# A change to a kernel

A Trainium2 kernel in Tile. Each change is traced through the code before it is run; then its result is given, and at the end why.

## The inputs

From the reference program:

~~~python
D_MODEL = 2048
BATCH = 1
SEQ = 256
DEPTH = 1
EPS = 1e-6
N_BRANCH = 3
BRANCH_WIDTH = D_MODEL // 4
SGU_GROUPS = 8
SGU_GROUP_DIM = BRANCH_WIDTH // SGU_GROUPS
SGU_CHUNK = 128
MOBA_HEADS = 8
MOBA_HEAD_DIM = BRANCH_WIDTH // MOBA_HEADS
MOBA_BLOCK = 256
MOBA_TOPK = 3
MOBA_QBLOCK = 64
POOL_WINDOWS = (2, 4, 8, 16)
POOL_GROUPS = 4
POOL_GROUP_DIM = BRANCH_WIDTH // POOL_GROUPS
IN_SPLIT_POINTS = tuple(BRANCH_WIDTH * i for i in range(1, 7))
IN_WIDTH = 6 * BRANCH_WIDTH + N_BRANCH * D_MODEL
D_FF = 11 * D_MODEL // 4
CONV_WIDTH = 3
N_MOD = 6
kernel_name = "hybrid_sgu_moba_pool_block"
_first_inputs = setup_inputs
_narrow_inputs = setup_inputs
~~~

The reference program's inputs, by name, type and shape:

~~~text
x: float32 [1, 256, 2048]
c: float32 [1, 2048]
g_pre_mix: float32 [1, 2048]
g_post_mix: float32 [1, 2048]
g_pre_ffn: float32 [1, 2048]
g_post_ffn: float32 [1, 2048]
w_ada: float32 [1, 2048, 12288]
b_ada: float32 [1, 12288]
w_in: float32 [1, 2048, 9216]
b_in: float32 [1, 9216]
sgu_norm_g: float32 [1, 512]
sgu_w: float32 [1, 8, 128, 128]
sgu_b: float32 [1, 8, 128]
pool_w: float32 [1, 4, 128, 128]
pool_scale: float32 [1, 512]
w_sgu_out: float32 [1, 512, 2048]
w_moba_out: float32 [1, 512, 2048]
w_pool_out: float32 [1, 512, 2048]
w_out: float32 [1, 2048, 2048]
w_up: float32 [1, 2048, 11264]
w_conv: float32 [1, 3, 11264]
b_conv: float32 [1, 11264]
w_down: float32 [1, 5632, 2048]
~~~

## The kernel

This version passes the check below. Parts that the changes do not touch are left out, as marked.

~~~python
from collections import deque
from contextlib import ExitStack
import concourse.bass as bass
import concourse.tile as tile
from concourse import mybir
from concourse.masks import make_identity
from concourse._compat import with_exitstack
F32 = mybir.dt.float32
F32R = mybir.dt.float32r
AF = mybir.ActivationFunctionType
ALU = mybir.AluOpType
AX = mybir.AxisListType
P = 128
T = 256
D = 2048
KT = D // P
BW = 512
NH = 8
HD = 64
DFF = 11 * D // 4
NJ = DFF // BW
EPS = 1e-6
P4_BUFS = 25
RAW_BUFS = 4
HL_BUFS = 6
LOAD_AHEAD = 4
SPLIT_AHEAD = 2
SPLITS = (2, 2, 4, 4, 4)
GATES_PRE = (0,)
FF_SPLIT = 3
FF_ENDS = (8, 16)
ADA2 = ((4, 0), (3, 0), (4, 1), (3, 1), (2, 0), (2, 1), (2, 2), (2, 3))
ADA_LATE = ((4, 2), (3, 2), (4, 3), (3, 3))
ADA_LATE_PE = ()
ADA1_DVE = ((1,4),(1,8),(1,12))
ADA2_PE = ()
ADA2_CUTS = (0, 6)
@with_exitstack
def kernel_body(
    ctx: ExitStack, tc: tile.TileContext,
    x, c, g_pre_mix, g_post_mix, g_pre_ffn, g_post_ffn, w_ada, b_ada, w_in, b_in,
    sgu_norm_g, sgu_w, sgu_b, pool_w, pool_scale, w_sgu_out, w_moba_out, w_pool_out,
    w_out, w_up, w_conv, b_conv, w_down, out,
):
    nc = tc.nc
    x, out = x[0], out[0]
    w_ada, w_in, w_out, w_up, w_down = w_ada[0], w_in[0], w_out[0], w_up[0], w_down[0]
    w_branch = (w_sgu_out[0], w_moba_out[0], w_pool_out[0])
    cp = ctx.enter_context(tc.tile_pool(name="cp", bufs=1))
    pp4 = ctx.enter_context(tc.tile_pool(name="p4", bufs=P4_BUFS))
    raws = ctx.enter_context(tc.tile_pool(name="raws", bufs=RAW_BUFS))
    hls = ctx.enter_context(tc.tile_pool(name="hls", bufs=HL_BUFS))
    accs = ctx.enter_context(tc.tile_pool(name="accs", bufs=4))
    ps_acc = ctx.enter_context(tc.tile_pool(name="ps_acc", bufs=3, space=bass.MemoryType.PSUM))
    ps_misc = ctx.enter_context(tc.tile_pool(name="ps_misc", bufs=2, space=bass.MemoryType.PSUM))
    def p4(name, shape=(4, 256), dt=F32):
        return pp4.tile([P, *shape], dt, name=name, tag="p4")
    def acc_ps(name):
        return ps_acc.tile([P, 4, 256], F32, name=name, tag="acc")
    def misc_ps(name):
        return ps_misc.tile([P, 512], F32, name=name, tag="misc")
    def row512(name):
        return accs.tile([P, 512], F32, name=name, tag="row")
    def ldma(dst, src):
        tc.keep_in_program_order(nc.sync.dma_start(dst, src))
    def bcast(src, off, n):
        return bass.AP(tensor=src.tensor, offset=src.offset + off, ap=[[0, P], [1, n]])
    def rows(src, off, n):
        return bass.AP(tensor=src.tensor, offset=src.offset + off, ap=[[P, n], [1, P]])
    crow = cp.tile([16, P], F32, name="crow")
    nc.sync.dma_start(crow, rows(c, 0, 16))
    eps = cp.tile([P, 1], F32, name="eps")
    nc.vector.memset(eps, EPS)
    warm = cp.tile([P, 1], F32, name="warm")
    nc.scalar.activation(warm, eps, AF.Silu)
    xq = {}
    def load_x(q, late_):
        xq[q] = p4(f"x{q}", (2, 512))
        (ldma if late_ else nc.sync.dma_start)(xq[q], x[:, q * 512:(q + 1) * 512].rearrange("(a p) n -> p a n", p=P))
    for q in range(4):
        load_x(q, False)
    t1 = cp.tile([108, P], F32, name="t1")
    t2 = cp.tile([96, P], F32, name="t2")
    nc.scalar.dma_start(t2, rows(b_ada, 0, 96))
    nc.scalar.dma_start(t1[0:16], rows(g_pre_mix, 0, 16))
    nc.scalar.dma_start(t1[16:32], rows(g_pre_ffn, 0, 16))
    nc.scalar.dma_start(t1[32:104], rows(b_in, 0, 72))
    nc.scalar.dma_start(t1[104:108], rows(pool_scale, 0, 4))
    ident = cp.tile([P, P], F32, name="ident")
    make_identity(nc, ident)
    ones = cp.tile([P, P], F32, name="ones")
    nc.vector.memset(ones, 1.0)
    inv32 = cp.tile([P, 1], F32, name="inv32")
    nc.vector.memset(inv32, 1.0 / 32.0)
    crow_s = cp.tile([16, P], F32, name="crow_s")
    nc.scalar.activation(crow_s, crow, AF.Silu)
    cond = cp.tile([P, 16], F32, name="cond")
    pt = misc_ps("pt_c")
    nc.tensor.transpose(pt[:, :16], crow_s, ident[:16, :16])
    nc.vector.tensor_copy(cond, pt[:, :16])
    condrep = cp.tile([P, 16, 32], F32, name="condrep")
    nc.vector.tensor_copy(condrep, cond[:, :, None].to_broadcast([P, 16, 32]))
    cols = cp.tile([P, 108], F32, name="cols")
    bada = cp.tile([P, 96], F32, name="bada")
    gpm, gpf, bin_c, psc = cols[:, 0:16], cols[:, 16:32], cols[:, 32:104], cols[:, 104:108]
    bq = cp.tile([P, 4], F32, name="bq")
    def load_cols():
        pt = misc_ps("pt_t1")
        nc.tensor.transpose(pt[:, :108], t1, ident[:108, :108])
        nc.vector.tensor_copy(cols, pt[:, :108])
        pt = misc_ps("pt_t2")
        nc.tensor.transpose(pt[:, :96], t2, ident[:96, :96])
        nc.vector.tensor_copy(bada, pt[:, :96])
        nc.vector.tensor_scalar(bq, bin_c[:, 8:12], 0.125, None, op0=ALU.mult)
    rcnt = cp.tile([P, 4, 16], F32, name="rcnt")
    nc.gpsimd.iota(rcnt, pattern=[[0, 4], [1, 16]], base=1, channel_multiplier=0,
                   allow_small_or_imprecise_dtypes=True)
    for gi in range(4):
        nc.vector.tensor_scalar(rcnt[:, gi], rcnt[:, gi], float(2 ** (gi + 1)), None, op0=ALU.min)
    nc.vector.reciprocal(rcnt, rcnt)
    s1 = cp.tile([P, 16], F32, name="s1")
    sh1 = cp.tile([P, 16], F32, name="sh1")
    s2 = cp.tile([P, 16], F32, name="s2")
    sh2 = cp.tile([P, 16], F32, name="sh2")
    late = {}
    def load_mix_params():
        late["bvb"] = bvb = p4("bvb", (2, 512))
        ldma(bvb[:, 0], bcast(b_in, 512, 512))
        ldma(bvb[:, 1], bcast(b_in, 2048, 512))
        t = p4("mixc", (8, 128))
        late["poolw"], late["bsb"] = t[:, 0:4], t[:, 4:8]
        ldma(t[:, 0:4], pool_w[0].rearrange("g c d -> c g d"))
        for half in range(2):
            ldma(t[half * 64:half * 64 + 64, 4:8],
                 bass.AP(tensor=sgu_b.tensor, offset=sgu_b.offset + half * 128,
                         ap=[[0, 64], [256, 4], [1, 128]]))
        t = p4("mixd", (1024,))
        late["sng"], late["dist"] = t[:, 0:512], t[:, 512:896]
        ldma(t[:, 0:512], bcast(sgu_norm_g, 0, 512))
        dist = late["dist"]
        for d, base, n in ((dist[:, 0:128], 0, 128), (dist[:, 128:384], 128, 256)):
            nc.gpsimd.iota(d, pattern=[[-1, n]], base=base, channel_multiplier=1,
                           allow_small_or_imprecise_dtypes=True)
            nc.gpsimd.affine_select(out=d, in_=d, pattern=[[-1, n]], compare_op=ALU.is_ge,
                                    fill=1.0e30, base=base, channel_multiplier=1)
    cv = cp.tile([P, 4, 88], F32, name="cv")
    def load_conv_params():
        for i in range(4):
            t3 = row512(f"t3_{i}")
            src = rows(w_conv, i * 2 * DFF, 88) if i < 3 else rows(b_conv, 0, 88)
            ldma(t3[:88, :128], src)
            late["t3", i] = t3
    def conv_param_cols():
        pt = misc_ps("pt_t3")
        for i in range(4):
            nc.tensor.transpose(pt[:, i * 88:i * 88 + 88], late["t3", i][:88, :128], ident[:88, :88])
        nc.vector.tensor_copy(cv, pt[:, :352].rearrange("p (a b) -> p a b", a=4))
    def rstd_from_sums(r, ss, tt):
        v = r[:, tt:tt + 1]
        nc.vector.tensor_reduce(v, ss[:, tt], axis=AX.X, op=ALU.add)
        nc.scalar.activation(v, v, AF.Sqrt, bias=eps, scale=1.0 / D)
        nc.vector.reciprocal(v, v)
    def sum_squares(src, ss, q, tt):
        junk = row512("junk")
        nc.scalar.activation(junk, src, AF.Square, accum_out=ss[:, tt, q:q + 1])
    def diag_of(d, r, tt):
        nc.vector.tensor_scalar(d[:, tt], ident, r[:, tt:tt + 1], None, op0=ALU.mult)
    def load_sqrt(after):
        nc.scalar.activation(warm, after, AF.Sqrt, bias=eps, scale=0.0)
    def scaled_transpose(xq, d, name):
        pt = acc_ps(name)
        for a in range(4):
            for tt in range(2):
                nc.tensor.matmul(pt[:, a, tt * 128:tt * 128 + 128],
                                 xq[:, tt, a * 128:(a + 1) * 128], d[:, tt], start=True, stop=True)
        return pt
    def split_act(dst_h, dst_l, src):
        nc.scalar.activation(dst_h, src, AF.Copy)
        nc.vector.tensor_tensor(dst_l, src, dst_h.bitcast(F32), op=ALU.subtract)
    def mm_b(ps, w, act, first, last):
        n = len(w)
        for i, (wh, wl) in enumerate(w):
            xh, xl = act(i)
            for nb in range(4):
                s = slice(nb * 128, nb * 128 + 128)
                st = first and i == 0 and nb % 2 == 0
                sp = last and i == n - 1
                nc.tensor.matmul(ps[:, nb], wh[:, s], xh, start=st, stop=False, skip_group_check=True)
                nc.tensor.matmul(ps[:, nb], wh[:, s], xl, start=False, stop=False, skip_group_check=True)
                nc.tensor.matmul(ps[:, nb], wl[:, s], xh, start=False, stop=sp, skip_group_check=True)
    def mm_a(ps, w, act, first, last, tts=(0, 1)):
        n = len(w)
        psv = ps.rearrange("p (a b) t -> p a (b t)", a=2)
        for i, (wh, wl) in enumerate(w):
# ... lines 195 to 202 left out
    items = []
    side = deque()
    pending = []
    def w_item(src, k0, nk, c0, *uses):
        w = 512 * len(uses)
        items.append(dict(kind="w", src=src[k0 * P:(k0 + nk) * P, c0:c0 + w], nk=nk, w=w, use=uses))
    def load(it):
        raw = raws.tile([P, 2048], F32, name="raw", tag="raw")
        v = raw[:, :it["nk"] * it["w"]].rearrange("p (k n) -> p k n", n=it["w"])
        nc.sync.dma_start(v, it["src"].rearrange("(k p) n -> p k n", p=P))
        it["raw"] = v
    def prep(it):
        if it["kind"] == "w":
            it["hl"] = []
            for u in range(it["w"] // 512):
                cs = slice(u * 512, u * 512 + 512)
                hl = []
                for k in range(0, it["nk"], 2):
                    n = min(2, it["nk"] - k)
                    h = hls.tile([P, 2, 512], F32R, name="wh", tag="wh")
                    l = hls.tile([P, 2, 512], F32R, name="wl", tag="wl")
                    nc.scalar.activation(h[:, :n], it["raw"][:, k:k + n, cs], AF.Copy)
                    nc.vector.tensor_tensor(l[:, :n], it["raw"][:, k:k + n, cs], h[:, :n].bitcast(F32),
                                            op=ALU.subtract)
                    hl += [(h[:, a], l[:, a]) for a in range(n)]
                it["hl"].append(hl)
        elif it["kind"] == "adad":
            it["use"](it["raw"])
    def fin_col(src, scale, sec, kt0, n):
        ps = misc_ps("fin")
        for i in range(n):
# ... lines 234 to 236 left out
        if sec in (1, 4):
# ... lines 238 to 241 left out
        else:
            d = (sh1 if sec == 0 else sh2)[:, kt0:kt0 + n]
            nc.vector.tensor_tensor(d, ps[:, :n], b, op=ALU.add)
    def ada_pe(sec, kt0, n):
        w = n * P
        kc = 16
        while kc * w > 2048:
            kc //= 2
        st = {}
        res = []
        for k0 in range(0, 16, kc):
            def use(raw, k0=k0):
                if k0 == 0:
                    st["ps"] = misc_ps("gemv")
                for kk in range(kc):
                    k = k0 + kk
                    q = k % 4
                    nc.tensor.matmul(st["ps"][q * 32:q * 32 + 32, :w], condrep[:, k], raw[:, kk],
                                     start=k < 4, stop=k >= 12)
                if k0 + kc == 16:
                    r = row512("grow")
                    nc.scalar.activation(r[:, :w], st["ps"][:, :w], AF.Copy)
                    fin_col(r, inv32, sec, kt0, n)
            c0 = sec * D + kt0 * P
            res.append(dict(kind="adap", src=w_ada[k0 * P:(k0 + kc) * P, c0:c0 + w], nk=kc, w=w, use=use))
        return res
    gtg = {}
    def ada_dve(sec, kt0, n):
        w = n * P
        kc = 16
        while kc * w > 2048:
            kc //= 2
        st = {}
        res = []
        row = sec in (2, 5)
        for k0 in range(0, 16, kc):
            def use(raw, k0=k0):
                if k0 == 0:
                    st["a"], st["b"] = row512("acca"), row512("accb")
                    if row:
                        nc.vector.memset(st["a"], 0.0)
                        off = sec * D + kt0 * P
                        ldma(st["a"][0:1], bass.AP(
                            tensor=b_ada.tensor, offset=b_ada.offset + off, ap=[[0, 1], [1, 512]]))
                for kk in range(kc):
                    k = k0 + kk
                    a = st["b" if k % 2 == 0 else "a"][:, :w]
                    sc = cond[:, k:k + 1]
                    if k == 0 or (k == 1 and not row):
                        nc.vector.tensor_scalar(a, raw[:, kk], sc, None, op0=ALU.mult)
                    else:
                        nc.vector.scalar_tensor_tensor(a, raw[:, kk], sc, a, op0=ALU.mult, op1=ALU.add)
                if k0 + kc == 16:
                    a = st["a"]
                    nc.vector.tensor_tensor(a[:, :w], a[:, :w], st["b"][:, :w], op=ALU.add)
                    def fin():
                        if row:
                            ps = misc_ps("gtrow")
                            nc.tensor.matmul(ps, ones, a, start=True, stop=True)
                            cb = kt0 // 4
                            g = gtg[sec, cb // 2][:, cb % 2]
                            nc.vector.tensor_tensor(g, ps, g, op=ALU.mult)
                        else:
                            fin_col(a, ones[:, 0:1], sec, kt0, n)
                    st["fin"] = fin
            c0 = sec * D + kt0 * P
            res.append(dict(kind="adad", src=w_ada[k0 * P:(k0 + kc) * P, c0:c0 + w], nk=kc, w=w, use=use,
                            fin=(lambda: st["fin"]()) if k0 + kc == 16 else None))
        return res
    def load_gtg(sec):
        src = g_post_mix if sec == 2 else g_post_ffn
        for h in range(2):
            t = cp.tile([P, 2, 512], F32, name=f"gtg{sec}_{h}", tag=f"gtg{h}")
            ldma(t, bcast(src, h * 1024, 1024))
            gtg[sec, h] = t
    ss1 = cp.tile([P, 2, 4], F32, name="ss1")
    xn = {}
    r1 = cp.tile([P, 2], F32, name="r1")
    d1 = cp.tile([P, 2, P], F32, name="d1", tag="diag")
    def x_stats():
        for tt in range(2):
            for q in range(4):
                sum_squares(xq[q][:, tt], ss1, q, tt)
            rstd_from_sums(r1, ss1, tt)
            diag_of(d1, r1, tt)
    def x_transpose(q):
        pt = scaled_transpose(xq[q], d1, "ptx")
        xn[q] = p4(f"xn{q}")
        nc.vector.tensor_copy(xn[q], pt)
        del xq[q]
    hh, hl = {}, {}
    def make_h(kt0, n):
        q, o = kt0 // 4, kt0 % 4
        if o == 0:
            hh[q], hl[q] = p4(f"hh{q}", dt=F32R), p4(f"hl{q}", dt=F32R)
        v = xn[q][:, o:o + n]
        for i in range(n):
            k = kt0 + i
            nc.vector.tensor_scalar(v[:, i], v[:, i], s1[:, k:k + 1], sh1[:, k:k + 1],
                                    op0=ALU.mult, op1=ALU.add)
        split_act(hh[q][:, o:o + n], hl[q][:, o:o + n], v)
    def h_of(kt0):
        return lambda i: (hh[(kt0 + i) // 4][:, (kt0 + i) % 4], hl[(kt0 + i) // 4][:, (kt0 + i) % 4])
    part = {}
    gate = {}
    def bias4(dst, src, func, col0, scale=1.0, bias=None):
        for nb in range(4):
            b = bin_c[:, col0 + nb:col0 + nb + 1] if bias is None else bias[:, nb:nb + 1]
            nc.scalar.activation(dst[:, nb], src[:, nb], func, bias=b, scale=scale)
    def v2(t):
        return t.rearrange("p (a b) t -> p a (b t)", a=2)
    def fin_block(name):
        p = part[name]
        if name == "u":
            bias4(p, p, AF.Gelu_apprx_tanh, 0)
        elif name == "v":
            nc.vector.tensor_tensor(v2(p), v2(p), late["bvb"][:, 0:1].to_broadcast([P, 2, 512]), op=ALU.add)
            nc.scalar.activation(p, p, AF.Gelu_apprx_tanh)
        elif name == "q":
            bias4(p, p, AF.Identity, 8, scale=0.125, bias=bq)
        elif name == "k":
            bias4(p, p, AF.Identity, 12)
        elif name == "a":
            nc.vector.tensor_tensor(v2(p), v2(p), late["bvb"][:, 1:2].to_broadcast([P, 2, 512]), op=ALU.add)
        elif name == "z":
            bias4(p, p, AF.Identity, 20)
    def gate_name(b, j):
        return f"g{b}{j}"
    def block_cols(name):
        if name[0] == "g":
            return 3072 + int(name[1]) * D + int(name[2]) * 512
        return 512 * "uvqkaz".index(name)
    cur = {}
    def block_use(name, kt0, nk, final, full):
        first = full and kt0 == 0 or not full
        def use(hl_):
            if first:
                cur[name] = acc_ps("ps_" + name)
            ps = cur[name]
            last = final if full else True
            (mm_a if name in "va" else mm_b)(ps, hl_, h_of(kt0), first, last)
            if not last:
                return
            def evac():
                if full:
                    g = gate[name] = p4(name)
                    b, j = int(name[1]), int(name[2])
                    bias4(g, ps, AF.Sigmoid, 24 + b * 16 + j * 4)
                    if name == "g23":
                        load_sqrt(g[:, 3, 0:1])
                    return
                if kt0 == 0:
                    part[name] = p4("part_" + name)
                    nc.scalar.activation(part[name], ps, AF.Copy)
                else:
                    nc.vector.tensor_tensor(part[name], part[name], ps, op=ALU.add)
                if final and name[0] != "g":
                    fin_block(name)
                elif final:
                    gate[name] = part[name]
            pending.append(evac)
        return use
    def block_items(names, kt0, nk, final, full):
        m = max(1, 4 // nk)
        while names:
            g = [names[0]]
            while len(g) < min(m, len(names)) and block_cols(names[len(g)]) == block_cols(g[0]) + 512 * len(g):
                g.append(names[len(g)])
            w_item(w_in, kt0, nk, block_cols(g[0]), *[block_use(x_, kt0, nk, final, full) for x_ in g])
            names = names[len(g):]
    def presplit_sigmoids(names):
        def f():
            for name in names:
                b, j = int(name[1]), int(name[2])
                bias4(gate[name], gate[name], AF.Sigmoid, 24 + b * 16 + j * 4)
        return f
    yh, yl = {}, {}
    def y_tiles(b):
        yh[b], yl[b] = p4(f"yh{b}", dt=F32R), p4(f"yl{b}", dt=F32R)
    sg = {}
    def sgu_w_load():
        sg["w"] = p4("sguw", (8, 128))
        ldma(sg["w"], sgu_w[0].rearrange("g t s -> t g s"))
        nc.gpsimd.affine_select(out=sg["w"], in_=sg["w"], pattern=[[0, 8], [-1, 128]],
                                compare_op=ALU.is_ge, fill=0.0, base=0, channel_multiplier=1)
    def sgu_wT():
        sg["wT"] = p4("sguwT", (8, 128))
        for h in range(2):
            pt = misc_ps("pt_w")
            for g in range(4):
                nc.tensor.transpose(pt[:, g * 128:g * 128 + 128], sg["w"][:, h * 4 + g], ident)
            nc.vector.tensor_copy(sg["wT"][:, h * 4:h * 4 + 4].rearrange("p a b -> p (a b)"), pt)
    def sgu_ln():
        gv = v2(part["v"])
        st = cp.tile([P, 2, 6], F32, name="bnst")
        mv = cp.tile([P, 2, 2], F32, name="bnmv")
        for tt in range(2):
            nc.vector.bn_stats(st[:, tt], gv[:, tt])
            nc.vector.bn_aggr(mv[:, tt], st[:, tt])
        rs = cp.tile([P, 2], F32, name="bnrs")
        nc.scalar.activation(rs, mv[:, :, 1], AF.Sqrt, bias=eps)
        nc.vector.reciprocal(rs, rs)
        nm = cp.tile([P, 2], F32, name="bnnm")
        for tt in range(2):
            nc.vector.scalar_tensor_tensor(nm[:, tt:tt + 1], mv[:, tt, 0:1], -1.0, rs[:, tt:tt + 1],
                                           op0=ALU.mult, op1=ALU.mult)
            nc.scalar.activation(gv[:, tt], gv[:, tt], AF.Identity, bias=nm[:, tt:tt + 1],
                                 scale=rs[:, tt:tt + 1])
        nc.vector.tensor_tensor(gv, gv, late["sng"][:, None, :].to_broadcast([P, 2, 512]), op=ALU.mult)
    def sgu_mix():
        vn = v2(part["v"])
        ps = acc_ps("sgu_ps")
        for cch in range(2):
            for g in range(8):
                o = (g % 2) * 64
                nc.tensor.matmul(ps[o:o + 64, g // 2, cch * 128:cch * 128 + 128],
                                 vn[:, cch, g * 64:g * 64 + 64], sg["wT"][:, g],
                                 start=True, stop=True)
        sg["ps"] = ps
    def sgu_fin():
        m = p4("sgu_m")
        for cch in range(2):
            s = slice(cch * 128, cch * 128 + 128)
            nc.vector.tensor_tensor(m[:, :, s], sg["ps"][:, :, s], late["bsb"], op=ALU.add)
        nc.vector.tensor_tensor(m, m, part["u"], op=ALU.mult)
        y_tiles(0)
        split_act(yh[0], yl[0], m)
        del part["u"], part["v"]
    pl = {}
    def pool_sums():
        z = part["z"]
        a, b = p4("pool_a"), p4("pool_b")
        src, bufs = z, (a, b)
        pl["w"] = []
        for lev in range(4):
            k = 1 << lev
            dst = bufs[lev % 2]
            nc.vector.tensor_tensor(dst[:, lev:, k:], src[:, lev:, k:], src[:, lev:, :-k], op=ALU.add)
            nc.scalar.activation(dst[:, lev:, :k], src[:, lev:, :k], AF.Copy)
            pl["w"].append(dst[:, lev])
            src = dst
        pl["p"] = b
    def pool_means():
        z = part["z"]
        hd = cp.tile([P, 4, 16], F32, name="pool_head")
        for gi in range(4):
            w = pl["w"][gi]
            nc.vector.tensor_tensor(hd[:, gi], w[:, :16], rcnt[:, gi], op=ALU.mult)
            nc.vector.scalar_tensor_tensor(w, w, 0.5 ** (gi + 1), z[:, gi], op0=ALU.mult, op1=ALU.subtract)
            nc.vector.tensor_tensor(w[:, :16], hd[:, gi], z[:, gi, :16], op=ALU.subtract)
    def pool_mm():
        ps = pl["ps"] = acc_ps("pool_ps")
        for gi in range(4):
            nc.tensor.matmul(ps[:, gi], late["poolw"][:, gi], pl["w"][gi], start=True, stop=True)
    def pool_fin():
        y = p4("pool_y")
        for gi in range(4):
            nc.vector.tensor_scalar(y[:, gi], pl["ps"][:, gi], psc[:, gi:gi + 1], None, op0=ALU.mult)
        y_tiles(2)
        split_act(yh[2], yl[2], y)
        del part["z"]
        pl.clear()
    at = {}
    def at_alloc():
        at["s1"] = [p4(f"s1_{g}") for g in range(2)]
        at["s0"] = p4("s0", (8, 128))
    def qk_of(h):
        o = (h % 2) * 64
        return part["q"][o:o + 64, h // 2], part["k"][o:o + 64, h // 2]
    def slope(h):
        return -(2.0 ** -(h + 1))
    def at_s1(g):
        ps = [misc_ps(f"at_s1_{par}") for par in range(2)]
        for i in range(2):
            for par in range(2):
                q, k = qk_of(g * 4 + i * 2 + par)
                nc.tensor.matmul(ps[par][:, i * 256:i * 256 + 256], q[:, 128:256], k, start=True, stop=True)
        for par in range(2):
            for i in range(2):
                h = i * 2 + par
                nc.vector.scalar_tensor_tensor(at["s1"][g][:, h], late["dist"][:, 128:384], slope(g * 4 + h),
                                               ps[par][:, i * 256:i * 256 + 256], op0=ALU.mult, op1=ALU.add)
    def at_s0():
        ps = [misc_ps(f"at_s0_{par}") for par in range(2)]
# ... lines 526 to 535 left out
    at_mx = cp.tile([P, 16], F32, name="at_mx")
    at_sm = cp.tile([P, 16], F32, name="at_sm")
    def at_max():
        for g in range(2):
            nc.vector.tensor_reduce(at_mx[:, g * 4:g * 4 + 4], at["s1"][g], axis=AX.X, op=ALU.max)
        nc.vector.tensor_reduce(at_mx[:, 8:16], at["s0"], axis=AX.X, op=ALU.max)
        nc.vector.tensor_scalar(at_mx, at_mx, -1.0, None, op0=ALU.mult)
    def at_exp(lo, hi):
        for i in range(lo, hi):
            t = at["s1"][i // 4][:, i % 4] if i < 8 else at["s0"][:, i - 8]
            nc.scalar.activation(t, t, AF.Exp, bias=at_mx[:, i:i + 1], accum_out=at_sm[:, i:i + 1])
    def at_norm():
        nc.vector.reciprocal(at_sm, at_sm)
        for i in range(16):
            t = at["s1"][i // 4][:, i % 4] if i < 8 else at["s0"][:, i - 8]
            nc.scalar.activation(t, t, AF.Copy, scale=at_sm[:, i:i + 1])
    def at_pt_alloc():
        at["pt0"] = [p4(f"pt0_{g}") for g in range(2)]
        at["pt1"] = p4("pt1", (8, 128))
    def at_pt0(h0):
        pt = misc_ps("at_pt0")
        for i in range(2):
            h = h0 + i
            nc.tensor.transpose(pt[:, i * 256:i * 256 + 128], at["s0"][:, h], ident)
            nc.tensor.transpose(pt[:, i * 256 + 128:i * 256 + 256], at["s1"][h // 4][:, h % 4, 0:128], ident)
        nc.scalar.activation(at["pt0"][h0 // 4][:, h0 % 4:h0 % 4 + 2].rearrange("p a b -> p (a b)"),
                             pt, AF.Copy)
    def at_pt1(h0):
        pt = misc_ps("at_pt1")
        for i in range(4):
            h = h0 + i
            nc.tensor.transpose(pt[:, i * 128:i * 128 + 128], at["s1"][h // 4][:, h % 4, 128:256], ident)
        nc.scalar.activation(at["pt1"][:, h0:h0 + 4].rearrange("p a b -> p (a b)"), pt, AF.Copy)
    def at_pv(h0):
        va = v2(part["a"])
        if h0 == 0:
            y_tiles(1)
        ps = misc_ps("at_pv")
# ... lines 574 to 581 left out
        nb = h0 // 2
        split_act(yh[1][:, nb:nb + 2].rearrange("p a b -> p (a b)"),
                  yl[1][:, nb:nb + 2].rearrange("p a b -> p (a b)"), ps)
    def at_done():
        at.clear()
        del part["q"], part["k"], part["a"]
    mh, ml = {}, {}
    def branch_item(b, j):
        def use(w):
            ps = acc_ps("ps_br")
            mm_b(ps, w, lambda i: (yh[b][:, i], yl[b][:, i]), True, True)
            def evac():
                g = gate[gate_name(b, j)]
                nc.vector.tensor_tensor(g, g, ps, op=ALU.mult)
                if b:
                    g0 = gate[gate_name(0, j)]
                    nc.vector.tensor_tensor(g0, g0, g, op=ALU.add)
                    del gate[gate_name(b, j)]
                if b == 2:
                    mh[j], ml[j] = p4(f"mh{j}", dt=F32R), p4(f"ml{j}", dt=F32R)
                    split_act(mh[j], ml[j], g0)
                    del gate[gate_name(0, j)]
            pending.append(evac)
        w_item(w_branch[b], 0, 4, j * 512, use)
    ss2 = cp.tile([P, 2, 4], F32, name="ss2")
    ss3 = cp.tile([P, 2, 4], F32, name="ss3")
    ss4 = cp.tile([P, 2, 4], F32, name="ss4")
    yg = {}
    x2 = {}
    r2 = cp.tile([P, 2], F32, name="r2")
    r3 = cp.tile([P, 2], F32, name="r3")
    r4 = cp.tile([P, 2], F32, name="r4")
    def out_evac(ps, n, tt):
        if tt == 0:
            yg[n] = p4(f"yg{n}", (2, 512))
        sum_squares(v2(ps)[:, tt], ss2, n, tt)
        nc.vector.tensor_tensor(yg[n][:, tt], v2(ps)[:, tt], gtg[2, n // 2][:, n % 2], op=ALU.mult)
    def out_item(n, kc):
        def act(k):
            return lambda i: (mh[k][:, i], ml[k][:, i])
        def use(w):
            if kc == 0:
                cur["o"] = acc_ps("ps_out")
            ps = cur["o"]
            if n < 3 or kc < 2:
                mm_a(ps, w, act(kc), kc == 0, kc == 3)
                if kc == 3:
                    pending.append(lambda: [out_evac(ps, n, tt) for tt in range(2)])
            elif kc == 2:
                cur["w"] = w
            else:
                for tt in range(2):
                    mm_a(ps, cur["w"], act(2), False, False, (tt,))
                    mm_a(ps, w, act(3), False, True, (tt,))
                    with tc.high_priority():
                        out_evac(ps, n, tt)
                        residual(tt)
        w_item(w_out, kc * 4, 4, n * 512, use)
    def residual(tt):
        rstd_from_sums(r2, ss2, tt)
        for n in range(4):
            x2[n] = xq[n]
            nc.vector.scalar_tensor_tensor(x2[n][:, tt], yg[n][:, tt], r2[:, tt:tt + 1], x2[n][:, tt],
                                           op0=ALU.mult, op1=ALU.add)
            sum_squares(x2[n][:, tt], ss3, n, tt)
        rstd_from_sums(r3, ss3, tt)
        if tt == 0:
            late["d2"] = cp.tile([P, 2, P], F32, name="d2", tag="diag")
        diag_of(late["d2"], r3, tt)
    def make_h2(q):
        hh[q], hl[q] = p4(f"h2h{q}", dt=F32R), p4(f"h2l{q}", dt=F32R)
# ... lines 653 to 672 left out
    upart = {}
    def conv(key, src, nb):
        j, half = key
        if nb == 0:
# ... lines 677 to 691 left out
        else:
# ... lines 693 to 696 left out
            del zc[key]
    def up_item(j, half, kt0, lo, hi):
        key = (j, half)
        def use(w):
            if kt0 == lo:
                cur[key] = acc_ps("ps_up")
            ps = cur[key]
            end = kt0 + 4 == hi
            mm_b(ps, w, h_of(kt0), kt0 == lo, end)
            if not end:
                return
            if (lo, hi) != (0, KT):
                def evac():
                    if lo == 0:
                        upart[key] = p4("upart")
                        nc.scalar.activation(upart[key], ps, AF.Copy)
                    else:
                        nc.vector.tensor_tensor(upart[key], upart[key], ps, op=ALU.add)
                pending.append(evac)
            if hi == KT:
                def src():
                    return upart[key] if key in upart else ps
                def last():
                    conv(key, src(), 3)
                    upart.pop(key, None)
                pending.append(lambda: side.extend([
                    [lambda: conv(key, src(), 0), lambda: conv(key, src(), 1)],
                    [lambda: conv(key, src(), 2), last]]))
        w_item(w_up, kt0, 4, half * DFF + j * 512, use)
    def down_item(j, n):
        last = j == NJ - 1
        def act(i):
            return ah[j][:, i], al[j][:, i]
        def evac(ps, tt):
            y = y2[n][:, tt]
            nc.vector.tensor_tensor(y, y, v2(ps)[:, tt], op=ALU.add)
            sum_squares(y, ss4, n, tt)
            nc.vector.tensor_tensor(y, y, gtg[5, n // 2][:, n % 2], op=ALU.mult)
        def use(w):
            ps = acc_ps("ps_dn")
            if last and n:
                cur["dn", n] = (ps, w, evac)
                if n == 3:
                    for tt in range(2):
                        for m in range(1, 4):
                            ps_, w_, evac_ = cur["dn", m]
                            mm_a(ps_, w_, act, True, True, (tt,))
                            with tc.high_priority():
                                evac_(ps_, tt)
                        with tc.high_priority():
                            finish(tt)
                return
            mm_a(ps, w, act, True, True)
            def flush_():
                if j == 0:
                    y2[n] = p4(f"y2_{n}", (2, 512))
                    nc.scalar.activation(y2[n], v2(ps), AF.Copy)
                elif last:
                    evac(ps, 0)
                    evac(ps, 1)
                else:
                    nc.vector.tensor_tensor(y2[n], y2[n], v2(ps), op=ALU.add)
                if n == 3:
                    del ah[j], al[j]
            pending.append(flush_)
        w_item(w_down, j * 4, 4, n * 512, use)
    def finish(tt):
        rstd_from_sums(r4, ss4, tt)
        for n in range(4):
            nc.vector.scalar_tensor_tensor(x2[n][:, tt], y2[n][:, tt], r4[:, tt:tt + 1], x2[n][:, tt],
                                           op0=ALU.mult, op1=ALU.add)
            (nc.sync if n % 2 else nc.scalar).dma_start(
                out[tt * P:(tt + 1) * P, n * 512:(n + 1) * 512], x2[n][:, tt])
    def call(fn):
        items.append(dict(kind="call", use=fn))
    def mix(a, b):
        global_n = len(a)
        res, bi = [], 0
        for i, it in enumerate(a):
            res.append(it)
            want = (i + 1) * len(b) // global_n
            res += b[bi:want]
            bi = want
        return res + b[bi:]
    def take_items(fn):
        n = len(items)
        fn()
        res = items[n:]
        del items[n:]
        return res
    pre = list("uvqkaz") + [gate_name(b, j) for b in range(3) for j in GATES_PRE]
    starts = [sum(SPLITS[:i]) for i in range(len(SPLITS))]
    ada2 = []
    for i, (sec, cb) in enumerate(ADA2):
        ada2 += ada_pe(sec, cb * 4, 4) if i in ADA2_PE else ada_dve(sec, cb * 4, 4)
    def ada1(sec, kt0, n):
        return (ada_dve if (sec, kt0) in ADA1_DVE else ada_pe)(sec, kt0, n)
    call(load_cols)
    call(x_stats)
    items += ada_pe(1, 0, SPLITS[0])
    call(lambda: x_transpose(0))
    items += ada_pe(0, 0, SPLITS[0])
    call(lambda: make_h(0, SPLITS[0]))
    for q in range(1, 4):
        call(lambda q=q: side.append([lambda: x_transpose(q)]))
    for i, n in enumerate(SPLITS):
        final = i == len(SPLITS) - 1
        def blocks(names):
            block_items(names, starts[i], n, final, False)
        if not final:
            k2, n2 = starts[i + 1], SPLITS[i + 1]
            extra = []
            if i == len(SPLITS) - 2:
                extra = ada2[:ADA2_CUTS[0]]
                del ada2[:ADA2_CUTS[0]]
            items += mix(take_items(lambda: blocks(pre)), sum([ada1(sec, k2, n2) for sec in (1, 0)], []) + extra)
            call(lambda k2=k2, n2=n2: make_h(k2, n2))
            if i == 1:
                call(lambda: load_gtg(2))
            if i == 2:
                call(load_mix_params)
                call(sgu_w_load)
        else:
            pos = len(items)
            blocks(pre[:6])
            call(lambda: side.extend([
                [sgu_wT], [sgu_ln, pool_sums], [sgu_mix, at_alloc], [sgu_fin, lambda: at_s1(0)],
                [lambda: at_s1(1)], [at_s0], [pool_means], [at_max, lambda: at_exp(0, 16), pool_mm],
                [pool_fin, at_norm], [at_pt_alloc, lambda: at_pt0(0), lambda: at_pt0(2)],
                [lambda: at_pt0(4), lambda: at_pt0(6)], [lambda: at_pt1(0), lambda: at_pt1(4)],
                [lambda: at_pv(0)], [lambda: at_pv(4)], [at_done],
                [presplit_sigmoids([gate_name(b, j) for j in GATES_PRE for b in range(3)])],
            ]))
            blocks(pre[6:])
            n1 = ADA2_CUTS[1]
            items[pos:] = mix(items[pos:], ada2[:n1])
            del ada2[:n1]
    rest = [j for j in range(4) if j not in GATES_PRE]
    def gate_full(j):
        for b in range(3):
            for kc in range(4):
                block_items([gate_name(b, j)], kc * 4, 4, kc == 3, True)
    def phase_mix():
        for j in rest[:-1]:
            gate_full(j)
        for j in list(GATES_PRE) + rest[:-1]:
            for b in range(3):
                branch_item(b, j)
        gate_full(rest[-1])
        for b in range(3):
            branch_item(b, rest[-1])
    main = take_items(phase_mix)
    wo = take_items(lambda: [out_item(n, kc) for n in range(4) for kc in range(4)])
    main = main + wo
    merged = mix(main[:-3], ada2)
    pos = next(i for i, it in enumerate(merged) if it is wo[0])
    merged.insert(pos, dict(kind="call", use=lambda: (load_conv_params(), [load_x(q, True) for q in range(4)])))
    merged.insert(pos + 4, dict(kind="call", use=conv_param_cols))
    items += merged + main[-3:]
    call("flush")
    call(yg.clear)
    def up_block(j, lo=0, hi=KT):
        for half in range(2):
            for kt0 in range(lo, hi, 4):
                up_item(j, half, kt0, lo, hi)
    def down_block(j):
        for n in range(4):
            down_item(j, n)
    def h2_part(lo, hi):
        with tc.high_priority():
            for q in range(lo // 4, hi // 4):
                make_h2(q)
    late_ada = list(ADA_LATE)
    lo = 0
    for i, hi in enumerate(FF_ENDS):
        call(lambda lo=lo, hi=hi: h2_part(lo, hi))
        nxt = FF_ENDS[i + 1] if i + 1 < len(FF_ENDS) else KT
        now = [x_ for x_ in late_ada if x_[1] * 4 < nxt]
        late_ada = [x_ for x_ in late_ada if x_ not in now]
        adas = sum([(ada_pe if x_ in ADA_LATE_PE else ada_dve)(x_[0], x_[1] * 4, 4) for x_ in now], [])
        def some():
            for j in range(FF_SPLIT):
                up_block(j, lo, hi)
        blocks_ = take_items(some)
        items += mix(blocks_, adas)
        lo = hi
    def ffn():
        for j in range(FF_SPLIT - 1):
            down_block(j)
        for j in range(FF_SPLIT, NJ):
            up_block(j)
            down_block(j - 1)
        down_block(NJ - 1)
    ada3 = sum([ada_dve(5, cb * 4, 4) for cb in range(4)], [])
    call(lambda: load_gtg(5))
    ff = take_items(ffn)
    items += mix(ff[:64], ada3) + ff[64:]
    call("flush")
    stream = [it for it in items if it["kind"] != "call"]
    state = {"l": 0, "p": 0, "u": 0}
    def flush():
        for f in pending:
            f()
        pending.clear()
    for it in items:
        if it["kind"] == "call":
            if it["use"] == "flush":
                flush()
                while side:
                    for f in side.popleft():
                        f()
            else:
                it["use"]()
            continue
        u = state["u"]
        while state["l"] < min(len(stream), u + LOAD_AHEAD + 1):
            load(stream[state["l"]])
            state["l"] += 1
        while state["p"] < min(len(stream), u + SPLIT_AHEAD + 1):
            prep(stream[state["p"]])
            state["p"] += 1
        flush()
        if it["kind"] == "w":
            for f, hl_ in zip(it["use"], it["hl"]):
                f(hl_)
        elif it["kind"] == "adap":
            it["use"](it["raw"])
        elif it["fin"]:
            it["fin"]()
        it.pop("hl", None)
        it.pop("raw", None)
        state["u"] += 1
        if it["kind"] == "w" and side:
            for f in side.popleft():
                f()
_INS = ['x', 'c', 'g_pre_mix', 'g_post_mix', 'g_pre_ffn', 'g_post_ffn', 'w_ada', 'b_ada', 'w_in', 'b_in',
        'sgu_norm_g', 'sgu_w', 'sgu_b', 'pool_w', 'pool_scale', 'w_sgu_out', 'w_moba_out', 'w_pool_out',
        'w_out', 'w_up', 'w_conv', 'b_conv', 'w_down']
_OUTS = [((1, 256, 2048), 'float32')]
def kernel(**inputs):
# ... lines 937 to 940 left out
    from concourse.bass_utils import run_bass_kernel_spmd as _run
    nc = _bacc.Bacc("TRN2", target_bir_lowering=False, num_devices=1)
    arrays, args = {}, []
    for name in _INS:
        a = _np.ascontiguousarray(inputs[name])
        arrays[f"in_{name}_dram"] = a
        args.append(nc.dram_tensor(f"in_{name}_dram", a.shape, _mybir.dt.from_np(a.dtype), kind="ExternalInput").ap())
    for i, (shape, dtype) in enumerate(_OUTS):
        dt = _mybir.dt.from_np(_np.dtype(dtype))
        args.append(nc.dram_tensor(f"out_{i}_dram", shape, dt, kind="ExternalOutput").ap())
# ... lines 951 to 956 left out
~~~

## The check

Each version is built for the chip and then run in the instruction-level simulator with its race detector on. The run must end, and the outputs must be finite and agree with the reference within bounds. A version can fail by a data race, a semaphore race, a deadlock, NaN or inf, wrong values, a read of memory that it has not written, or a refusal by the build. The simulator fills memory that was never written with NaN and refuses most reads of bytes that still belong to an earlier tile. Tile gives a tile its slot at its first write; tiles of one tag take their slots in the order in which the code first writes them, while other ready work may be reordered; a deadlock over slots is found when the kernel is built. The race detector takes semaphore waits and drains, with what follows from them, as order. Queue order serves between TensorE's matmuls and transposes, except in the row-tile case below; on another engine it does not order a compute instruction's write after an earlier compute instruction's read, whatever the distance. It also counts as data races, when nothing orders them, two engines on one PSUM bank and 32-partition quadrant, reads included; two matmuls from different row tiles of one tiling mode into one bank and quadrant; and two Pool instructions in which different Q7 cores both read or both write the same 16 partitions, the cores being counted from each operand's start partition. A wait on an engine's compute instruction covers its earlier compute instructions. Most reads of SBUF or PSUM bytes last written under another tensor's name are refused, padding included.

## Change 1, to the kernel above

~~~diff
--- before.py
+++ after.py
@@ -24,17 +24,19 @@
 RAW_BUFS = 4
 HL_BUFS = 6
 LOAD_AHEAD = 4
-SPLIT_AHEAD = 2
-SPLITS = (2, 2, 4, 4, 4)
-GATES_PRE = (0,)
+SPLIT_AHEAD = 3
+SPLITS = (2, 4, 6, 4)
+GATES_PRE = (0, 1)
 FF_SPLIT = 3
 FF_ENDS = (8, 16)
 ADA2 = ((4, 0), (3, 0), (4, 1), (3, 1), (2, 0), (2, 1), (2, 2), (2, 3))
 ADA_LATE = ((4, 2), (3, 2), (4, 3), (3, 3))
-ADA_LATE_PE = ()
-ADA1_DVE = ((1,4),(1,8),(1,12))
+ADA_LATE_PE = ((4, 2),)
+LEAD = 3
+LATE_SKIP = 0
+ADA1_DVE = ((0, 2), (0, 3), (1, 2), (1, 3))
 ADA2_PE = ()
-ADA2_CUTS = (0, 6)
+ADA2_CUTS = (0, 0)
 @with_exitstack
 def kernel_body(
     ctx: ExitStack, tc: tile.TileContext,
@@ -79,13 +81,14 @@
         (ldma if late_ else nc.sync.dma_start)(xq[q], x[:, q * 512:(q + 1) * 512].rearrange("(a p) n -> p a n", p=P))
     for q in range(4):
         load_x(q, False)
-    t1 = cp.tile([108, P], F32, name="t1")
+    t1 = cp.tile([112, P], F32, name="t1")
     t2 = cp.tile([96, P], F32, name="t2")
     nc.scalar.dma_start(t2, rows(b_ada, 0, 96))
     nc.scalar.dma_start(t1[0:16], rows(g_pre_mix, 0, 16))
     nc.scalar.dma_start(t1[16:32], rows(g_pre_ffn, 0, 16))
     nc.scalar.dma_start(t1[32:104], rows(b_in, 0, 72))
     nc.scalar.dma_start(t1[104:108], rows(pool_scale, 0, 4))
+    nc.scalar.dma_start(t1[108:112], rows(sgu_norm_g, 0, 4))
     ident = cp.tile([P, P], F32, name="ident")
     make_identity(nc, ident)
     ones = cp.tile([P, P], F32, name="ones")
@@ -100,14 +103,15 @@
     nc.vector.tensor_copy(cond, pt[:, :16])
     condrep = cp.tile([P, 16, 32], F32, name="condrep")
     nc.vector.tensor_copy(condrep, cond[:, :, None].to_broadcast([P, 16, 32]))
-    cols = cp.tile([P, 108], F32, name="cols")
+    cols = cp.tile([P, 112], F32, name="cols")
     bada = cp.tile([P, 96], F32, name="bada")
     gpm, gpf, bin_c, psc = cols[:, 0:16], cols[:, 16:32], cols[:, 32:104], cols[:, 104:108]
+    sng = cols[:, 108:112]
     bq = cp.tile([P, 4], F32, name="bq")
     def load_cols():
         pt = misc_ps("pt_t1")
-        nc.tensor.transpose(pt[:, :108], t1, ident[:108, :108])
-        nc.vector.tensor_copy(cols, pt[:, :108])
+        nc.tensor.transpose(pt[:, :112], t1, ident[:112, :112])
+        nc.vector.tensor_copy(cols, pt[:, :112])
         pt = misc_ps("pt_t2")
         nc.tensor.transpose(pt[:, :96], t2, ident[:96, :96])
         nc.vector.tensor_copy(bada, pt[:, :96])
@@ -134,9 +138,8 @@
             ldma(t[half * 64:half * 64 + 64, 4:8],
                  bass.AP(tensor=sgu_b.tensor, offset=sgu_b.offset + half * 128,
                          ap=[[0, 64], [256, 4], [1, 128]]))
-        t = p4("mixd", (1024,))
-        late["sng"], late["dist"] = t[:, 0:512], t[:, 512:896]
-        ldma(t[:, 0:512], bcast(sgu_norm_g, 0, 512))
+        t = p4("mixd", (384,))
+        late["dist"] = t
         dist = late["dist"]
         for d, base, n in ((dist[:, 0:128], 0, 128), (dist[:, 128:384], 128, 256)):
             nc.gpsimd.iota(d, pattern=[[-1, n]], base=base, channel_multiplier=1,
@@ -327,19 +330,22 @@
     def x_transpose(q):
         pt = scaled_transpose(xq[q], d1, "ptx")
         xn[q] = p4(f"xn{q}")
-        nc.vector.tensor_copy(xn[q], pt)
+        nc.scalar.activation(xn[q], pt, AF.Copy)
         del xq[q]
     hh, hl = {}, {}
-    def make_h(kt0, n):
-        q, o = kt0 // 4, kt0 % 4
-        if o == 0:
-            hh[q], hl[q] = p4(f"hh{q}", dt=F32R), p4(f"hl{q}", dt=F32R)
-        v = xn[q][:, o:o + n]
-        for i in range(n):
-            k = kt0 + i
-            nc.vector.tensor_scalar(v[:, i], v[:, i], s1[:, k:k + 1], sh1[:, k:k + 1],
-                                    op0=ALU.mult, op1=ALU.add)
-        split_act(hh[q][:, o:o + n], hl[q][:, o:o + n], v)
+    def make_h(lo, hi):
+        while lo < hi:
+            q, o = lo // 4, lo % 4
+            n = min(hi - lo, 4 - o)
+            if o == 0:
+                hh[q], hl[q] = p4(f"hh{q}", dt=F32R), p4(f"hl{q}", dt=F32R)
+            v = xn[q][:, o:o + n]
+            for i in range(n):
+                k = lo + i
+                nc.scalar.activation(v[:, i], v[:, i], AF.Identity, scale=s1[:, k:k + 1],
+                                     bias=sh1[:, k:k + 1])
+            split_act(hh[q][:, o:o + n], hl[q][:, o:o + n], v)
+            lo += n
     def h_of(kt0):
         return lambda i: (hh[(kt0 + i) // 4][:, (kt0 + i) % 4], hl[(kt0 + i) // 4][:, (kt0 + i) % 4])
     part = {}
@@ -372,25 +378,25 @@
             return 3072 + int(name[1]) * D + int(name[2]) * 512
         return 512 * "uvqkaz".index(name)
     cur = {}
-    def block_use(name, kt0, nk, final, full):
-        first = full and kt0 == 0 or not full
+    def block_use(name, kt0, nk, lo, hi):
         def use(hl_):
-            if first:
+            if kt0 == lo:
                 cur[name] = acc_ps("ps_" + name)
             ps = cur[name]
-            last = final if full else True
-            (mm_a if name in "va" else mm_b)(ps, hl_, h_of(kt0), first, last)
+            last = kt0 + nk == hi
+            (mm_a if name in "va" else mm_b)(ps, hl_, h_of(kt0), kt0 == lo, last)
             if not last:
                 return
             def evac():
-                if full:
+                if (lo, hi) == (0, KT):
                     g = gate[name] = p4(name)
                     b, j = int(name[1]), int(name[2])
                     bias4(g, ps, AF.Sigmoid, 24 + b * 16 + j * 4)
                     if name == "g23":
                         load_sqrt(g[:, 3, 0:1])
                     return
-                if kt0 == 0:
+                final = hi == KT
+                if lo == 0:
                     part[name] = p4("part_" + name)
                     nc.scalar.activation(part[name], ps, AF.Copy)
                 else:
@@ -401,13 +407,18 @@
                     gate[name] = part[name]
             pending.append(evac)
         return use
-    def block_items(names, kt0, nk, final, full):
-        m = max(1, 4 // nk)
+    def pieces(lo, hi):
+        n = -(-(hi - lo) // 4)
+        cuts = [lo + (hi - lo) * i // n for i in range(n + 1)]
+        return [(x_, y_ - x_) for x_, y_ in zip(cuts, cuts[1:])]
+    def block_items(names, lo, hi):
+        m = max(1, 4 // (hi - lo))
         while names:
             g = [names[0]]
             while len(g) < min(m, len(names)) and block_cols(names[len(g)]) == block_cols(g[0]) + 512 * len(g):
                 g.append(names[len(g)])
-            w_item(w_in, kt0, nk, block_cols(g[0]), *[block_use(x_, kt0, nk, final, full) for x_ in g])
+            for kt0, nk in pieces(lo, hi):
+                w_item(w_in, kt0, nk, block_cols(g[0]), *[block_use(x_, kt0, nk, lo, hi) for x_ in g])
             names = names[len(g):]
     def presplit_sigmoids(names):
         def f():
@@ -447,7 +458,6 @@
                                            op0=ALU.mult, op1=ALU.mult)
             nc.scalar.activation(gv[:, tt], gv[:, tt], AF.Identity, bias=nm[:, tt:tt + 1],
                                  scale=rs[:, tt:tt + 1])
-        nc.vector.tensor_tensor(gv, gv, late["sng"][:, None, :].to_broadcast([P, 2, 512]), op=ALU.mult)
     def sgu_mix():
         vn = v2(part["v"])
         ps = acc_ps("sgu_ps")
@@ -462,7 +472,9 @@
         m = p4("sgu_m")
         for cch in range(2):
             s = slice(cch * 128, cch * 128 + 128)
-            nc.vector.tensor_tensor(m[:, :, s], sg["ps"][:, :, s], late["bsb"], op=ALU.add)
+            for nb in range(4):
+                nc.vector.scalar_tensor_tensor(m[:, nb, s], sg["ps"][:, nb, s], sng[:, nb:nb + 1],
+                                               late["bsb"][:, nb], op0=ALU.mult, op1=ALU.add)
         nc.vector.tensor_tensor(m, m, part["u"], op=ALU.mult)
         y_tiles(0)
         split_act(yh[0], yl[0], m)
@@ -496,7 +508,7 @@
     def pool_fin():
         y = p4("pool_y")
         for gi in range(4):
-            nc.vector.tensor_scalar(y[:, gi], pl["ps"][:, gi], psc[:, gi:gi + 1], None, op0=ALU.mult)
+            nc.scalar.activation(y[:, gi], pl["ps"][:, gi], AF.Copy, scale=psc[:, gi:gi + 1])
         y_tiles(2)
         split_act(yh[2], yl[2], y)
         del part["z"]
@@ -769,12 +781,11 @@
                 out[tt * P:(tt + 1) * P, n * 512:(n + 1) * 512], x2[n][:, tt])
     def call(fn):
         items.append(dict(kind="call", use=fn))
-    def mix(a, b):
-        global_n = len(a)
-        res, bi = [], 0
+    def mix(a, b, lead=0, skip=0):
+        res, bi, n = [], 0, max(1, len(a) - lead - skip)
         for i, it in enumerate(a):
             res.append(it)
-            want = (i + 1) * len(b) // global_n
+            want = min(len(b), max(0, i + 1 - skip) * len(b) // n)
             res += b[bi:want]
             bi = want
         return res + b[bi:]
@@ -785,35 +796,38 @@
         del items[n:]
         return res
     pre = list("uvqkaz") + [gate_name(b, j) for b in range(3) for j in GATES_PRE]
-    starts = [sum(SPLITS[:i]) for i in range(len(SPLITS))]
+    ends = [sum(SPLITS[:i + 1]) for i in range(len(SPLITS))]
     ada2 = []
-    for i, (sec, cb) in enumerate(ADA2):
-        ada2 += ada_pe(sec, cb * 4, 4) if i in ADA2_PE else ada_dve(sec, cb * 4, 4)
-    def ada1(sec, kt0, n):
-        return (ada_dve if (sec, kt0) in ADA1_DVE else ada_pe)(sec, kt0, n)
+    for sec, cb in ADA2:
+        ada2 += (ada_pe if (sec, cb) in ADA2_PE else ada_dve)(sec, cb * 4, 4)
+    def ada1(i):
+        lo, hi = ends[i] - SPLITS[i], ends[i]
+        return sum([(ada_dve if (sec, i) in ADA1_DVE else ada_pe)(sec, kt0, n)
+                    for sec in (1, 0) for kt0, n in pieces(lo, hi)], [])
     call(load_cols)
     call(x_stats)
-    items += ada_pe(1, 0, SPLITS[0])
+    first = ada1(0)
+    items += first[:len(first) // 2]
     call(lambda: x_transpose(0))
-    items += ada_pe(0, 0, SPLITS[0])
-    call(lambda: make_h(0, SPLITS[0]))
+    items += first[len(first) // 2:]
+    call(lambda: make_h(0, ends[0]))
     for q in range(1, 4):
         call(lambda q=q: side.append([lambda: x_transpose(q)]))
-    for i, n in enumerate(SPLITS):
-        final = i == len(SPLITS) - 1
+    for i, hi in enumerate(ends):
+        final = hi == KT
+        lo = hi - SPLITS[i]
         def blocks(names):
-            block_items(names, starts[i], n, final, False)
+            block_items(names, lo, hi)
         if not final:
-            k2, n2 = starts[i + 1], SPLITS[i + 1]
             extra = []
             if i == len(SPLITS) - 2:
                 extra = ada2[:ADA2_CUTS[0]]
                 del ada2[:ADA2_CUTS[0]]
-            items += mix(take_items(lambda: blocks(pre)), sum([ada1(sec, k2, n2) for sec in (1, 0)], []) + extra)
-            call(lambda k2=k2, n2=n2: make_h(k2, n2))
-            if i == 1:
+            items += mix(take_items(lambda: blocks(pre)), ada1(i + 1) + extra, LEAD)
+            call(lambda i=i: make_h(ends[i], ends[i + 1]))
+            if i == len(SPLITS) - 3:
                 call(lambda: load_gtg(2))
-            if i == 2:
+            if i == len(SPLITS) - 2:
                 call(load_mix_params)
                 call(sgu_w_load)
         else:
@@ -834,8 +848,7 @@
     rest = [j for j in range(4) if j not in GATES_PRE]
     def gate_full(j):
         for b in range(3):
-            for kc in range(4):
-                block_items([gate_name(b, j)], kc * 4, 4, kc == 3, True)
+            block_items([gate_name(b, j)], 0, KT)
     def phase_mix():
         for j in rest[:-1]:
             gate_full(j)
@@ -878,7 +891,7 @@
             for j in range(FF_SPLIT):
                 up_block(j, lo, hi)
         blocks_ = take_items(some)
-        items += mix(blocks_, adas)
+        items += mix(blocks_, adas, 0, LATE_SKIP)
         lo = hi
     def ffn():
         for j in range(FF_SPLIT - 1):
@@ -894,6 +907,8 @@
     call("flush")
     stream = [it for it in items if it["kind"] != "call"]
     state = {"l": 0, "p": 0, "u": 0}
+    def held(it):
+        return it["w"] // 512 * ((it["nk"] + 1) // 2) if it["kind"] == "w" else 0
     def flush():
         for f in pending:
             f()
@@ -913,12 +928,17 @@
             load(stream[state["l"]])
             state["l"] += 1
         while state["p"] < min(len(stream), u + SPLIT_AHEAD + 1):
-            prep(stream[state["p"]])
+            nxt = stream[state["p"]]
+            if state["p"] > u and held(nxt) + sum(map(held, stream[u:state["p"]])) > HL_BUFS:
+                break
+            prep(nxt)
             state["p"] += 1
         flush()
         if it["kind"] == "w":
-            for f, hl_ in zip(it["use"], it["hl"]):
-                f(hl_)
+            for i, hl_ in enumerate(it["hl"]):
+                it["use"][i](hl_)
+                if i + 1 < len(it["hl"]):
+                    flush()
         elif it["kind"] == "adap":
             it["use"](it["raw"])
         elif it["fin"]:
~~~

### Trace

1. The diff in order, no judgement.
 - Constants: `SPLIT_AHEAD` 3, `SPLITS` (2,4,6,4), `GATES_PRE` (0,1), `ADA2_CUTS` (0,0), new `LEAD`/`LATE_SKIP`, other DVE/PE choices for ada groups (tags "p4", "row", "misc").
 - `t1`/`cols` grow 108→112; `sng = cols[:, 108:112]`; tile "mixd" shrinks to 384.
 - `x_transpose`, `make_h` and `pool_fin` move work to ScalarE; `make_h` takes (lo, hi).
 - `block_use`/`block_items` use `pieces`, with one acc tile across pieces.
 - `sgu_ln` drops the norm gain; `sgu_fin` multiplies by `sng`.
 - `mix` gets lead/skip; `ada1`, `ends` and the loop are rewritten.
 - `held` limits `prep`; a flush runs between the uses of one item.

2. Parameter rows. Rows 0-15, 16-31, 32-103, 104-107 and 108-111 of `t1` are all loaded by DMA before `nc.tensor.transpose(pt[:, :112], t1, ident[:112, :112])`. The copy fills all 112 columns, so `sng` is written in `load_cols`, the first call. The data in `cols` grows by 16 bytes per partition; `t1` stays 512 bytes.

3. Is the gain applied to the right channel? `sgu_mix` puts group g at partitions `(g % 2) * 64`, block `g // 2`, so a channel is 128*nb+p. `rows(sgu_norm_g, 0, 4)` transposed gives `sng[p, nb]` = gain[128*nb+p]. The mix sums over positions, so a per-channel factor commutes with it, and the bias is added afterwards. `scalar_tensor_tensor` has one PSUM tensor input (`sg["ps"]`); `bsb` and the scalar are in SBUF. This agrees with the Trainium skill's PSUM page, which allows a VectorE instruction at most one tensor input from PSUM. Values hold.

4. ScalarE forms. `activation(..., AF.Identity, scale=s1, bias=sh1)` computes scale*in+bias, the old expression. Copy with a [P,1] scale is PSUM to SBUF in `pool_fin`. The Trainium skill's ScalarE page gives exactly `func(scale * in + bias)` with pointer operands. Legal.

5. K ranges. `ends` = 2, 6, 12, 16. `make_h(0,2)`: q0, o0. `make_h(2,6)`: q0 o2 n2, then q1 o0 n2, allocating hh1. `make_h(6,12)`: q1 o2 n2, q2 o0 n4. `make_h(12,16)`: q3. Each column is written once. xn1..xn3 come from side steps popped on the first three w items of split 0, before `make_h(2,6)`.

6. `pieces(6,12)` gives (6,3),(9,3); `pieces(0,16)` gives four of 4. With nk=3 a raw holds 1536 of 2048 elements, and the hl pairs are n=2 and n=1. `block_use` starts at `kt0 == lo` and stops at 12; `cur[name]` persists, one acc tile of three. For a split block `evac` stores when lo==0, adds otherwise, and when hi==16 calls `fin_block` unless the block is a gate. `mm_a` is partly left out; its call signature is unchanged.

7. ada. `ada1(1)` is PE, (2,4) per section. `ada1(2)` is DVE with n=3: w=384, kc 16→8→4 (1536), four items per group. All fins are used before the matching `make_h`. `fin_col` is partly left out, but its printed part takes n. With lead 3 over 6 items, n=3 and `want` is capped by len(b); nothing is lost.

8. hl slots with `SPLIT_AHEAD` 3. Could a fourth w item exceed 6 pairs? Items hold 2 each, and `held(nxt) + sum(...) > HL_BUFS` breaks at 8. `state["p"] > u` lets item u always be prepped. In a two-use item, the flush evacuates the first use's acc before the second allocates. Closed.

9. Row slots (4). Deeper prep can leave X.a, Y.a and Y.b live at X's fin; X.b is freed by the add in prep. One slot stays for junk or grow. The hard place is `load_conv_params`, needing four. Merged: a=49, b=32; before wo[0] come 36*32//49=23 ada items; item 23, the last of (2,1), follows wo[0] and is already prepped. So X.a blocks t3_3 until its fin, which needs only loaded data and a misc slot. Its `gtrow` precedes pt_t3 in code. Group 6's accumulators queue behind t3, and that fin does not need them. No cycle.

10. Gain tiles before `out_evac`. (2,1) ends after wo0; (2,2), item 27, after i=42 (wo6); (2,3), item 31, after i=48 (wo12). Evacuations come after wo7, wo11 and at wo15. Each fin precedes its reader in code.

11. p4 slots (25), with three more gate parts. Is there a cycle? After `make_h(12,16)`: hh/hl 8, parts 12 = 20; bvb, mixc, mixd, sguw = 24; bvb is freed by a's `fin_block`. At `sgu_wT`: 24, then sguw is freed, 23; pool_a and pool_b make 25. `sgu_m` waits for `sgu_mix`, which frees sguwT and v: 24. u goes after the multiply, yh0/yl0 make 25, m is freed: 24. s1_0: 25. s1_1 would be the 26th.

12. Who frees a slot for s1_1? Later in code `pool_means` is the last reader of z. It needs only pool_sums' tiles, z, `rcnt` and the cp tile `hd`, no p4 tile and no misc bank, so it is ready work while s1_1's DVE write waits. z frees, s1_1 enters at 25. s0 is then blocked; `pool_mm` frees pool_a, pool_b and mixc. It needs poolw and an acc slot; the g parts ahead of it drain without a new p4 tile, while g02 keeps its acc slot, since its own gate tile is allocated only at its evacuation, and g02 plus pool_ps fit in three. So s0 enters. Both misc tiles held by `at_s1(1)` are not needed by either.

13. Onward: at_s0 frees mixd, q, k: 20 live. pool_y, yh2, yl2 make 23, y goes, 22; pt0_0 and g02 24; pt0_1 25. pt1 waits for s0, whose last reads are `at_pt0(4)` and `at_pt0(6)`: it enters at 25. s1 tiles go after `at_pt1`, then yh1/yl1 make 25, and `at_pv` frees a, pt0, pt1. Then 23 at most with g12 and g22. Branches shrink it; x reloads at 8 live.

14. Order of the 16 side steps: six on pre gates, ten on gate_full(2), so `presplit_sigmoids` runs at g22's second item, before any branch evacuation. Late `ada_pe(4,8,4)` holds one misc bank over four items, leaving one for others; its grow row frees at its fin.

15. Weighing. No wrong index, unwritten read or illegal operand was found; cross-engine moves are ordered by Tile's dependencies. The riskiest new demand is s1_1 as a 26th p4 tile, closed by the z reads in `pool_means` and the `pool_mm` matmuls, which need no p4 slot. That depends on reordering, so some deadlock risk remains. The forecast is a pass.

Verdict before the run: it passes the check (chance of passing: 73 in 100).

### Result

The version passed the check.

## Why change 1 passed

A near version deadlocked:

~~~text
DeadlockException: Deadlock detected!
Tile ps_k_295 (needed by I-296, InstMatmult from kernel.py::189) is waiting for a slot of tag 'acc' of pool 'ps_acc' (bufs=3); all of that tag's slots are held by ps_q_282, ps_u_262, ps_v_275.
Tile wh_401 (needed by I-403, InstActivation from kernel.py::225) is waiting for a slot of tag 'wh' (without tag= or offset=, a tile's tag is its name) of pool 'hls' (bufs=6); all of that tag's slots are held by wh_193, wh_375, wh_379, wh_383, wh_387, wh_397.
[cut]
~~~

From that version to this one (the hunks that bear on the fault; 15 others are left out):

~~~diff
--- before.py
+++ after.py
@@ -25,6 +25,6 @@
 HL_BUFS = 6
 LOAD_AHEAD = 4
-SPLIT_AHEAD = 2
-SPLITS = (1,3,4,4,4)
+SPLIT_AHEAD = 3
+SPLITS = (2, 4, 6, 4)
 GATES_PRE = (0, 1)
 FF_SPLIT = 3
@@ -403,11 +408,16 @@
             pending.append(evac)
         return use
-    def block_items(names, kt0, nk, final, full):
-        m = max(1, 4 // nk)
+    def pieces(lo, hi):
+        n = -(-(hi - lo) // 4)
+        cuts = [lo + (hi - lo) * i // n for i in range(n + 1)]
+        return [(x_, y_ - x_) for x_, y_ in zip(cuts, cuts[1:])]
+    def block_items(names, lo, hi):
+        m = max(1, 4 // (hi - lo))
         while names:
             g = [names[0]]
             while len(g) < min(m, len(names)) and block_cols(names[len(g)]) == block_cols(g[0]) + 512 * len(g):
                 g.append(names[len(g)])
-            w_item(w_in, kt0, nk, block_cols(g[0]), *[block_use(x_, kt0, nk, final, full) for x_ in g])
+            for kt0, nk in pieces(lo, hi):
+                w_item(w_in, kt0, nk, block_cols(g[0]), *[block_use(x_, kt0, nk, lo, hi) for x_ in g])
             names = names[len(g):]
     def presplit_sigmoids(names):
@@ -895,4 +908,6 @@
     stream = [it for it in items if it["kind"] != "call"]
     state = {"l": 0, "p": 0, "u": 0}
+    def held(it):
+        return it["w"] // 512 * ((it["nk"] + 1) // 2) if it["kind"] == "w" else 0
     def flush():
         for f in pending:
@@ -914,10 +929,15 @@
             state["l"] += 1
         while state["p"] < min(len(stream), u + SPLIT_AHEAD + 1):
-            prep(stream[state["p"]])
+            nxt = stream[state["p"]]
+            if state["p"] > u and held(nxt) + sum(map(held, stream[u:state["p"]])) > HL_BUFS:
+                break
+            prep(nxt)
             state["p"] += 1
         flush()
         if it["kind"] == "w":
-            for f, hl_ in zip(it["use"], it["hl"]):
-                f(hl_)
+            for i, hl_ in enumerate(it["hl"]):
+                it["use"][i](hl_)
+                if i + 1 < len(it["hl"]):
+                    flush()
         elif it["kind"] == "adap":
             it["use"](it["raw"])
~~~

The easiest place to break is one weight item feeding several blocks. In the near version `SPLITS` began with 1, so `m = max(1, 4 // nk)` made u, v, q, k one item, and `for f, hl_ in zip(it["use"], it["hl"])` ran all four uses without a flush. The message prints the result: ps_k waits for an `acc` slot while ps_u, ps_v and ps_q hold all three.

Likely the cycle closes through p4, which the cut message does not show. After the item, `x_transpose(1)` is popped, so xn1 comes before `part_u` in p4 order. xn1 needs `ptx`, whose acc slot comes after ps_k; ps_k needs u's evacuation, which writes `part_u`. The `wh` wait fits as a consequence: k's one tile, four of the next item and one of g10 are six.

Now the smallest split is 2, so an item has at most two uses, and `if i + 1 < len(it["hl"]): flush()` emits u's evacuation before v allocates. Two acc tiles plus `ptx` would fit in three even without that flush (not run). The `held` break stops preparation at six `wh` tiles.

The deciding rule, first writes in code order within a tag, comes from the check's description; the slot counts come from code and message.

On a chip. No chip run of this version is shown, and a pass in the simulator leaves that open.

The trace in hindsight. Step 8 decided it: every weight item holds 2, a fourth would make 8, and the flush runs between uses. It did not follow the p4 order of xn1 against `part_u`, which likely closed the near version's cycle.

Recounted: 36*32//49 = 23, item 27 after wo6, item 31 after wo12, s1_1 as the 26th p4 tile, 8 live at the x reload.

The pass settles step 12's doubt, that z and the pool tiles free in time, and step 9's row-slot question. Steps 6 and 7 rested partly on the left-out lines of `mm_a` and `fin_col`.

To carry over. When a change alters how many blocks share one weight item, count the accumulator tiles opened before the first evacuation is emitted, and check whether a later step puts a tile of the evacuation's tag ahead of it in code order.
